# A change to a kernel

A Trainium2 kernel in raw Bass. Each change is traced through the code before it is run; then its result is given, and at the end why.

## The inputs

From the reference program:

~~~python
D_MODEL = 1024
BATCH = 1
SEQ = 4096
DEPTH = 1
DEC_BATCH = 1
DEC_SEQ = 32
PAST_LEN = 4096
CHUNK = 64
D_MIX = D_MODEL
D_A = D_MIX // 2
D_B = D_MIX - D_A
CONV_A = 3
CONV_B = 31
RMS_EPS = 1e-6
LN_EPS = 1e-5
D_IN = 4 * D_A + 3 * D_B
SPLITS = [D_A, 2 * D_A, 3 * D_A, 4 * D_A, 4 * D_A + D_B, 4 * D_A + 2 * D_B]
kernel_name = "hybrid_shortconv_conformerconv_stream_step"
_drawn_inputs = setup_inputs
def setup_inputs(seed: int = 0) -> dict:
    key = jax.random.key(seed)
    ks = jax.random.split(key, 14)
    f32 = jnp.float32
    return {
        "x_prompt": jax.random.normal(ks[0], (BATCH, SEQ, D_MODEL), f32),
        "x_sample": jax.random.normal(ks[1], (DEC_BATCH, DEC_SEQ, D_MODEL), f32),
        "state_conv_a": jax.random.normal(ks[2], (DEPTH, DEC_BATCH, CONV_A - 1, D_A), f32),
        "state_conv_b": 0.5 * jax.random.normal(ks[3], (DEPTH, DEC_BATCH, CONV_B - 1, D_B), f32),
        "norm_g": 1.0 + 0.02 * jax.random.normal(ks[4], (DEPTH, D_MODEL), f32),
        "w_in": jax.random.normal(ks[5], (DEPTH, D_MODEL, D_IN), f32) * D_MODEL ** -0.5,
        "conv_a_w": jax.random.normal(ks[6], (DEPTH, CONV_A, D_A), f32) * CONV_A ** -0.5,
        "conv_b_w": jax.random.normal(ks[7], (DEPTH, CONV_B, D_B), f32) * CONV_B ** -0.5,
        "conv_b_bias": 0.02 * jax.random.normal(ks[8], (DEPTH, D_B), f32),
        "ln_b_g": 1.0 + 0.02 * jax.random.normal(ks[9], (DEPTH, D_B), f32),
        "ln_b_b": 0.02 * jax.random.normal(ks[10], (DEPTH, D_B), f32),
        "w_out": jax.random.normal(ks[11], (DEPTH, D_MIX, D_MODEL), f32) * D_MIX ** -0.5,
        "final_norm_g": 1.0 + 0.02 * jax.random.normal(ks[12], (D_MODEL,), f32),
    }
def setup_inputs(seed=0):
    import zlib
    import numpy as np
    out = dict(_drawn_inputs(seed))
    spreads = {}
    factors = {'conv_b_bias': 6.37, 'ln_b_g': 8.0, 'ln_b_b': 8.0, 'final_norm_g': 2.888}
    for name, (base, spread) in spreads.items():
        noise = np.random.default_rng([zlib.crc32(name.encode()), seed]).standard_normal(out[name].shape)
        drawn = base * np.exp(spread * noise) if base else spread * noise
        out[name] = __import__('jax').numpy.asarray(drawn.astype(out[name].dtype))
    for name, factor in factors.items():
        out[name] = (out[name] * factor).astype(out[name].dtype)
    return out
~~~

## The kernel

This version passes the check below. Parts that the changes do not touch are left out, as marked.

~~~python
import concourse.bass as bass
from concourse import mybir
from contextlib import ExitStack
F32 = mybir.dt.float32
F32R = mybir.dt.float32r
I32 = mybir.dt.int32
ALU = mybir.AluOpType
ACT = mybir.ActivationFunctionType
P = 128
D = 1024
KC = D // P
DA = 512
JT = DA // P
SEQ, SAMPLE = 4096, 32
# ... lines 15 to 19 left out
TB = 460
# ... lines 21 to 24 left out
STAT_ROWS = TB // STAT_COLS
HALF = KC // 2
# ... lines 27 to 32 left out
UNITS = 5
PERIODS = UNITS * G14
# ... lines 35 to 53 left out
P1, P5, P6, P2, P7, P3, P4 = range(7)
# ... lines 55 to 113 left out
def tap_plan():
    todo = [(job, k) for job in range(JOBS) for k in range(KB)]
    before, after, end = {}, {}, {}
    for n in range(PERIODS):
        quota = tap_quota(n)
        before[n], after[n] = [], []
        for part, limit in ((before[n], min(4, quota)), (after[n], quota)):
            while todo and len(before[n]) + len(after[n]) < limit:
                job, k = todo[0]
                made = period_of("ga", job // JT, job % JT) + 1
# ... lines 124 to 132 left out
OB = 512
RT = OB // P
OBLOCKS = SEQ // OB
PAIRS = SEQ // (2 * P)
ACC_BANK, STAT_BANK, SQUARE_BANK = 6, 7, 6
# ... lines 138 to 141 left out
RAW_E, RAW_F, STAGE = 1, 2, 3
OUT_FORMS = [P1, P2, P3, P5, P7, P6, P4]
# ... lines 144 to 148 left out
def form_step(n):
    e, j = divmod(n - II - 1, FORM_PERIODS)
    return (e, j) if 0 <= e < JT and j < len(OUT_FORMS) else None
def form_done(e, j):
    return len(OUT_FORMS) * e + j + 1
def build_program(nc, A):
    ctx = ExitStack()
    with ctx:
        def sb(name, shape, dt=F32, scope=ctx):
            return scope.enter_context(nc.sbuf_tensor(name, shape, dt))
# ... lines 159 to 162 left out
        def sem(name):
            return ctx.enter_context(nc.semaphore(name))
# ... lines 165 to 182 left out
        minus_half = sb("minus_half", [P, 1])
        eps = sb("rms_eps", [P, 1])
# ... lines 185 to 191 left out
        ssq = sb("half_row_mean_sq", [P, 4])
        mean_sq = sb("row_mean_sq_eps", [P, 4])
        rstd = sb("rstd", [P, 2])
# ... lines 195 to 201 left out
        spread = sb("rstd_spread", [P, TB + 4], F32, early)
# ... lines 203 to 215 left out
        oa = sb("out_a", [P, JT, OB])
# ... lines 217 to 230 left out
        ps = ctx.enter_context(nc.psum_tensor("ps", [P, 8, 512], F32))
# ... lines 232 to 355 left out
        ln = sem("ln_steps")
# ... lines 357 to 359 left out
        ln_cols_sum = sem("ln_columns_summed")
        ln_cols_var = sem("ln_columns_var")
        ln_cols_rstd = sem("ln_columns_rstd")
# ... lines 363 to 369 stand in the diff
        h_sq = sem("h_halves_squared")
        h_part = sem("h_mean_square_parts")
        h_rstd = sem("h_rstd")
# ... lines 373 to 389 left out
        def wait_tile(eng, n, t):
# ... lines 391 to 394 left out
            else:
                eng.wait_ge(product_done, product(n, P4))
        def wait_evacuated(eng, n, t):
            if kind(n) == "zz" or t in (0, 2):
                eng.wait_ge(act_made, ACT_AT[n, TILE_QUARTER[t]])
            else:
                eng.wait_ge(dve_made, DVE_AT[n, F2[kind(n)] + ("1" if t == 1 else "2")])
# ... lines 402 to 471 left out
        def ln_event(L, step):
            at = {"centre": 1, "squares": 3, "normalised": 4}
            if L == 0:
                return at.get(step, 6)
            return 6 + 5 * (L - 1) + at.get(step, 5)
# ... lines 477 to 480 left out
        def wait_out_a(eng, m):
            if m == 0:
                eng.wait_ge(oa_first_in, 16)
            else:
                eng.wait_ge(oa_in, 16 * (m // 2 + 1))
        def out_a(m):
            if m == 0:
                return oa_first[:, :, 0:P], oa_first[:, :, P:2 * P]
            at = 2 * P * (m % 2)
            return oa[:, :, at:at + P], oa[:, :, at + P:at + 2 * P]
        def out_b(m):
            at = 2 * P * (m % 2)
            rows = cb[m // 2 % 2]
            return rows[:, :, at:at + P], rows[:, :, at + P:at + 2 * P]
        def form_at(m, i):
            return 7 * m + i
        def form_part(m, i, part, f32=False):
            place = (FORMS_F32 if f32 else FORMS)[form_at(m, i) % FORM_PLACES]
            return place[:, part, :].rearrange("p (e t) -> p e t", e=JT)
        def wait_form_free(eng, m, i):
            f = form_at(m, i)
            if f >= FORM_PLACES:
                eng.wait_ge(out_done, f - FORM_PLACES + 1)
            elif f < 5:
                eng.wait_ge(half_done, 52 + f)
# ... lines 506 to 538 stand in the diff
            chan = lambda t: t.rearrange("(j p) k -> p j k", p=P)
            consts = [(wb[:, :, :], chan(A["conv_b_w"])), (wa[:, :, :], chan(A["conv_a_w"])),
# ... lines 541 to 567 left out
            def spread_rstd(w, b):
# ... lines 569 to 573 left out
                sp.dma_start(spread[:, 0:TB], rstd_d[:, at:at + TB].to_broadcast([P, TB])).then_inc(x_spread, 16)
# ... lines 575 to 651 left out
            def spill(n):
# ... lines 653 to 655 left out
                def stored(first):
                    part = sets[:, s, first:first + blocks, :].rearrange("p b t -> p (b t)")
# ... lines 658 to 694 left out
            def first_loads(g, c):
# ... lines 696 to 701 left out
                if g == 11 and c in (0, 2):
                    if c == 0:
# ... lines 704 to 706 left out
                        sp.wait_ge(ln, ln_event(0, "squares"))
# ... lines 708 to 719 left out
            def load_x_rows(m):
                if m >= 2:
                    sp.wait_ge(y_out[m % 2], 32 * (m // 2))
                if m == PAIRS:
# ... lines 724 to 727 left out
            def store_y(m, t):
                sp.wait_ge(y_done, 2 * m + t + 1)
# ... lines 730 to 737 stand in the diff
                sp.wait_ge(ln, ln_event(L - 1, "gated"))
                w = ln_width(L)
# ... lines 740 to 747 stand in the diff
            for r in range(4):
                src = A["xT"][0, :, r // 2].rearrange("p (k t) -> p k t", t=TB)
# ... lines 750 to 766 left out
            sp.dma_start(spread[:, 0:TB], rstd_d[:, at:at + TB].to_broadcast([P, TB])).then_inc(first_rstd_in, 16)
# ... lines 768 to 821 left out
            for s in range(2):
                sp.wait_ge(spill_ab[s], ab_sent(PERIODS - 2 + s))
                sp.wait_ge(spill_dc[s], dc_sent(PERIODS - 2 + s))
# ... lines 825 to 830 left out
            sp.dma_start(fgain[:, :], A["final_norm_g"].to_broadcast([P, D])).then_inc(fg_in, 16)
            for m in range(PAIRS):
                L = m // 2
                for i in range(7):
# ... lines 835 to 845 left out
                    if t == 12 and L + 2 <= OBLOCKS:
                        load_zb(L + 2)
            for t in range(2):
                store_y(PAIRS - 1, t)
# ... lines 850 to 852 left out
            for s in range(2):
                sp.wait_ge(y_out[s], 16 * PAIRS)
        @block.gpsimd
        def _(pool):
            pool.memset(ones[:, :], 1.0).then_inc(ready0, 1)
            pool.memset(eps[:, :], RMS_EPS).then_inc(ready0, 1)
            pool.memset(ln_eps[:, :], LN_EPS).then_inc(ready0, 1)
            pool.memset(minus_half[:, :], -0.5).then_inc(ready0, 1)
            pool.memset(mean_w_f32[:, :], 1.0 / DA).then_inc(ready0, 1)
            pool.memset(ident[:, :], 0.0).then_inc(ready0, 1)
# ... lines 863 to 877 stand in the diff
                pool.tensor_tensor(mean_sq[rows, 0:1], ssq[rows, 0:1], eps[rows, :], ALU.add).then_inc(last_ms, 1)
                pool.wait_ge(last_ms, 1)
                pool.wait_ge(last_sq, 2)
                pool.tensor_tensor(mean_sq[rows, 2:3], ssq[rows, 1:2], mean_sq[rows, 0:1], ALU.add).then_inc(last_ms, 1)
                pool.wait_ge(last_ms, 2)
                pool.tensor_tensor(rstd[rows, 0:1], mean_sq[rows, 2:3], minus_half[rows, :], ALU.pow).then_inc(last_rstd, 1)
            def x_row_rstd(b, count):
# ... lines 885 to 889 left out
                pool.tensor_tensor(x_rs[0:STAT_ROWS, cols], x_var[0:STAT_ROWS, cols],
                                   minus_half[0:STAT_ROWS, :].to_broadcast([STAT_ROWS, STAT_COLS]),
                                   ALU.pow).then_inc(x_rstd, 1)
            def x_mean_square(w, b):
                cols = slice(STAT_COLS * b, STAT_COLS * (b + 1))
                pool.wait_ge(row_sq, 8 * (w - 1) + STAT_COLS * (b + 1))
                pool.tensor_tensor(x_var[0:STAT_ROWS, cols], x_sq_sum[0:STAT_ROWS, cols],
                                   eps[0:STAT_ROWS, :].to_broadcast([STAT_ROWS, STAT_COLS]), ALU.add).then_inc(x_ms, 1)
            def x_scale(w, e):
                pool.wait_ge(x_gain, 16 * (w - 1) + e + 1)
                pool.wait_ge(x_spread, 16 * stat_count(w, e // KC))
                part = st[:, e // HALF, e % HALF, :]
                pool.tensor_tensor(part, part, spread[:, 0:TB], ALU.mult).then_inc(x_scaled, 1)
# ... lines 903 to 914 left out
            def weight_sums(g):
# ... lines 916 to 922 left out
                pool.tensor_tensor(low(4), w21, w22, ALU.add).then_inc(w_sum, 1)
# ... lines 924 to 990 left out
            def last_quarter(n):
# ... lines 992 to 994 left out
                pool.tensor_tensor(sets[:, s, QC, :], sets[:, s, QC, :], sets[:, s, QD, :],
                                   ALU.add).then_inc(c22_made, 1)
            def sums(L):
                w, s = ln_width(L), L % 2
                pool.wait_ge(cb_in[s], cb_arrived(L))
                if L == 0:
                    pool.wait_ge(wr_out, 16 * FORM_STEPS)
                else:
                    pool.wait_ge(ln, ln_event(L - 1, "gated" if L == 1 else "squares"))
                pool.tensor_tensor(ta[:, :, 0:w], cb[s][:, 0:2, 0:w], cb[s][:, 2:4, 0:w],
                                   ALU.add).then_inc(ln_sum, 1)
                pool.wait_ge(ln_sum, 2 * L + 1)
                pool.tensor_tensor(ta[:, 0, 0:w], ta[:, 0, 0:w], ta[:, 1, 0:w], ALU.add).then_inc(ln_sum, 1)
            def sum_low(L):
                w = ln_width(L)
                pool.wait_ge(ln_sum_hi, L + 1)
                pool.tensor_tensor(ta_split[:, 0, 0:w], ta[:, 0, 0:w], ta_split[:, 1, 0:w].bitcast(F32),
                                   ALU.subtract).then_inc(ln_sum_lo, 1)
            def column_rstd(L):
                c = col_tiles(L)
                pool.wait_ge(ln_cols_var, L + 1)
                pool.tensor_tensor(rstd_cols[:, 0:c], var_cols[:, 0:c], minus_half[:, :].to_broadcast([P, c]),
                                   ALU.pow).then_inc(ln_cols_rstd, 1)
            def out_form_step(e, j):
# ... lines 1019 to 1021 left out
                made = ring_f32[:, STAGE, 1, :]
                of = {P1: b11, P2: b21, P3: b22, P5: made, P7: b12, P6: b11, P4: b21}[OUT_FORMS[j]]
                if j < 3:
                    pool.wait_ge(wr_in, 32 * (e + 1))
                else:
# ... lines 1027 to 1031 left out
                    x, y, op = {3: (b12, b11, ALU.subtract), 4: (b22, b12, ALU.subtract), 5: (b12, b11, ALU.add),
                                6: (b21, b11, ALU.subtract)}[j]
                    pool.tensor_tensor(of, x, y, op).then_inc(wr_sum, 1)
                    pool.wait_ge(wr_sum, JT * e + j - 2)
# ... lines 1036 to 1048 stand in the diff
                pool.tensor_tensor(sample_rows[:, part, 0:SAMPLE], (cb[0] if x else oa)[:, :, 0:SAMPLE],
                                   sample_rows[:, part, SAMPLE:2 * SAMPLE].bitcast(F32), ALU.subtract).then_inc(sample_lo, 1)
            x_row_rstd(0, 1)
            pool.wait_ge(first_row_sq, STAT_COLS)
            pool.tensor_tensor(x_var[0:STAT_ROWS, STAT_COLS:2 * STAT_COLS], x_sq_sum[0:STAT_ROWS, STAT_COLS:2 * STAT_COLS],
                               eps[0:STAT_ROWS, :].to_broadcast([STAT_ROWS, STAT_COLS]), ALU.add).then_inc(x_ms, 1)
# ... lines 1055 to 1079 left out
            for n in range(III, PERIODS):
# ... lines 1081 to 1086 left out
                if g == 5:
                    sum_low(0)
                for part in range(3):
                    for r in late_split(n, part):
                        late_low(r)
                    if part == 0 and g == 10:
                        column_rstd(0)
                if g == 4:
                    sums(0)
                if g == 13:
                    form_low(0, P1)
# ... lines 1098 to 1133 stand in the diff
            def first_square(r):
                act.wait_ge(first_x_in[r], 16)
                act.activation(first_squares[:, 2 * r:2 * r + 2, :], st[:, r // 2, 2 * (r % 2):2 * (r % 2) + 2, :],
                               ACT.Square, scale=RMS_SCALE).then_inc(first_sq, 1)
            def first_mean_square():
                act.wait_ge(first_stat, 1)
                act.activation(x_var[0:STAT_ROWS, 0:STAT_COLS], first_stats, ACT.Identity,
                               bias=eps[0:STAT_ROWS, :]).then_inc(x_ms, 1)
            def first_row_square(c):
                act.wait_ge(first_rows_in[c], 16)
                part = first_rows[0:STAT_ROWS, c, :]
                act.activation(part, part, ACT.Square, scale=RMS_SCALE,
# ... lines 1146 to 1151 left out
            def times_gain(w, e):
# ... lines 1153 to 1155 left out
                part = st[:, x, e % HALF, :]
                act.activation(part, part, ACT.Copy, scale=gain[:, k:k + 1]).then_inc(x_gain, 1)
# ... lines 1158 to 1166 left out
            def weight_high(g, p):
                if p < 2:
                    wait_chunks_free(act, g)
                    act.wait_ge(w_in[p][g % 2], 16 * (g // 2 + 1))
                    of = raw_weights(g, p)
                else:
                    act.wait_ge(w_sum, 4 * g + 2 * p - 2)
                    of = chunks(g, 2 * p, 2 * p + 2, True)[:, :, 1, :]
                act.activation(chunks(g, 2 * p, 2 * p + 2)[:, :, 0, :], of, ACT.Copy).then_inc(
# ... lines 1176 to 1186 left out
            def form_high(w, i):
# ... lines 1188 to 1192 left out
                for h in range(2):
                    k = slice(2 * h, 2 * h + 2)
                    of = xf_f32[:, i, HALF + 2 * h:HALF + 2 * h + 2, :] if src[2] is None else st[:, src[2], k, :]
                    act.activation(xf[:, i, k, :], of, ACT.Copy).then_inc(xf_hi, 1)
            def x8_high(r):
                act.wait_ge(x_scaled, 48 + 4 * (r // 2) + 4)
                act.wait_ge(product_done, product(III - 1, P1))
# ... lines 1200 to 1210 left out
            def copy(n, i, quarter, copied):
                bank = set_banks(n)[0 if i == P5 else 2]
                act.wait_ge(product_done, product(n, i))
                act.activation(sets[:, n % 2, quarter, :], ps[:, bank, 0:TB], ACT.Copy).then_inc(copied, 1)
            def gate_in_place(n):
# ... lines 1216 to 1218 left out
                for x, name in enumerate(act_ops(n)):
# ... lines 1220 to 1223 left out
                    else:
                        act.wait_ge(c22_made, n - II + 1)
                        src = ps[:, set_banks(n)[2], 0:TB] if name == "D" else q
                        if name == "D":
                            act.wait_ge(product_done, product(n, P4))
                        act.activation(q, src, FUNC[kind(n)]).then_inc(act_made, 1)
            def out_form_high(e, j):
                f = form_done(e, j) - 1
                need(act, wr_out, 16 * f)
                if j < 3:
                    act.wait_ge(wr_in, 32 * (e + 1))
                else:
                    act.wait_ge(wr_sum, JT * e + j - 2)
                of = {P1: ring_f32[:, RAW_E, 0, :], P2: ring_f32[:, RAW_F, 0, :], P3: ring_f32[:, RAW_F, 1, :],
                      P5: ring_f32[:, STAGE, 1, :], P7: ring_f32[:, RAW_E, 1, :], P6: ring_f32[:, RAW_E, 0, :],
# ... lines 1239 to 1254 stand in the diff
                    act.wait_ge(out_done, 7 * PAIRS - FORM_PLACES + 1)
                    act.wait_ge(oa_in, 16 * (OBLOCKS + 1))
                else:
                    act.wait_ge(ln, ln_event(OBLOCKS, "gated"))
                part = slice(JT * x, JT * (x + 1))
                act.activation(sample_rows[:, part, SAMPLE:2 * SAMPLE], (cb[0] if x else oa)[:, :, 0:SAMPLE],
                               ACT.Copy).then_inc(sample_hi, 1)
            def squares(L):
                w, s = ln_width(L), L % 2
                act.wait_ge(ln, ln_event(L, "centre"))
                act.activation(tb[:, :, 0:w], cb[s][:, 0:2, 0:w], ACT.Square).then_inc(ln_sq, 1)
                act.wait_ge(ln_mean, L + 1)
                act.activation(ta[:, :, 0:w], cb[s][:, 2:4, 0:w], ACT.Square).then_inc(ln_sq, 1)
            def sum_high(L):
                w = ln_width(L)
                act.wait_ge(ln_sum, 2 * L + 2)
                act.activation(ta_split[:, 1, 0:w], ta[:, 0, 0:w], ACT.Copy).then_inc(ln_sum_hi, 1)
# ... lines 1272 to 1276 left out
            def silus(L):
                w, s = ln_width(L), L % 2
                act.wait_ge(ln, ln_event(L, "normalised"))
                for j in range(JT):
                    act.activation(cb[s][:, j, 0:w], cb[s][:, j, 0:w], ACT.Silu, scale=ln_g[:, j:j + 1],
                                   bias=ln_b[:, j:j + 1]).then_inc(ln_silu, 1)
            def half_square(m, i):
                row, half = OUT_ADDS[i]
                act.wait_ge(h_add, added(m, i))
                if m == 0:
                    act.wait_ge(taps_done, KB * JOBS)
                need(act, h_sq, 4 * m + [P2, P7, P3, P4].index(i))
                act.activation(ps[:, SQUARE_BANK, :], h_part_of(m, i), ACT.Square, scale=RMS_SCALE,
                               accum_out=ssq[:, 2 * row + (half if row == 0 else 1 - half):
                                             2 * row + (half if row == 0 else 1 - half) + 1]).then_inc(h_sq, 1)
# ... lines 1292 to 1344 left out
            for n in range(II, III):
# ... lines 1346 to 1357 left out
                if begins:
                    form_high(unit(n), P3)
# ... lines 1360 to 1365 left out
                copy(n, P6, QB, copied_b)
                if begins:
                    form_high(unit(n), P4)
                if ends and w < 4:
                    form_high(w, P5)
# ... lines 1371 to 1382 stand in the diff
                g = n - III
                for r in late_split(n, 0):
                    late_high(r)
                if n == III:
                    gate_in_place(n - 1)
                if g == 5:
                    sum_high(0)
                if g == 12:
                    for r in late_split(n, 1):
                        late_high(r)
                    silus(0)
# ... lines 1394 to 1402 left out
                if g == 7:
                    squares(0)
                if g == 12:
                    form_high_of(0, P1)
            for m in range(PAIRS):
                for i in range(7):
                    if m == 0 and i == 0:
                        form_high_of(0, P5)
# ... lines 1411 to 1443 stand in the diff
            half_square(PAIRS - 1, P4)
            def sum_of_high(h):
                act.wait_ge(last_half, h + 1)
                act.wait_ge(last_h, 3 * h + 1)
                act.activation(last_x[:, DA * h:DA * (h + 1)], ps[SAMPLE:2 * SAMPLE, LAST_BANKS[h][1], :],
# ... lines 1449 to 1455 stand in the diff
                               scale=RMS_SCALE, accum_out=ssq[0:SAMPLE, h:h + 1]).then_inc(last_sq, 1)
            sum_of_high(0)
# ... lines 1458 to 1462 left out
            act.activation(last_gained[:, DA:], last_gained[:, DA:], ACT.Copy, scale=rstd[0:SAMPLE, 0:1]).then_inc(last_y, 1)
        @block.vector
        def _(dve):
            def first_sums():
                sq = first_squares
                for r in range(1, 4):
                    dve.wait_ge(first_sq, r + 1)
                    need(dve, first_sum, r - 1)
                    dve.tensor_tensor(sq[:, 0:2], sq[:, 0:2], sq[:, 2 * r:2 * r + 2], ALU.add).then_inc(first_sum, 1)
                dve.wait_ge(first_sum, 3)
                dve.tensor_tensor(sq[:, 0:1], sq[:, 0:1], sq[:, 1:2], ALU.add).then_inc(first_sum, 1)
            def first_x_scale(b, ks=range(KC)):
# ... lines 1475 to 1481 left out
                for k in ks:
# ... lines 1483 to 1486 left out
                    part = st[:, 2 * b + k // HALF, k % HALF, :]
                    dve.scalar_tensor_tensor(part, part, gain[:, k:k + 1], rs, ALU.mult, ALU.mult).then_inc(x01_scaled, 1)
            def first_x_low(b, rs):
                w = 2 if b else 1
                for r in rs:
                    dve.wait_ge(x01_hi, x01_parts(b, r))
                    k = w * r
                    dve.tensor_tensor(standing_x(b, 1, k, k + w), st[:, 2 * b + k // HALF, k % HALF:k % HALF + w, :],
                                      standing_x(b, 0, k, k + w).bitcast(F32), ALU.subtract).then_inc(x01_lo, 1)
# ... lines 1496 to 1519 left out
            def form_low(w, i):
                dve.wait_ge(xf_hi, 14 * (w - 1) + 2 * HI_ORDER.index(i) + 2)
                src = {P1: 0, P2: 1, P3: 3, P7: 2, P6: 0, P4: 1}.get(i)
                of = xf_f32[:, P5, HALF:, :] if i == P5 else st[:, src, :, :]
                dve.tensor_tensor(xf[:, i, HALF:, :], of, xf[:, i, 0:HALF, :].bitcast(F32),
                                  ALU.subtract).then_inc(xf_lo, 1)
# ... lines 1526 to 1631 left out
            def tap(job, k):
                uu, j = job // JT, job % JT
                w = ACC_W[uu]
                window, part = v[:, job % 2, k:k + w], acc_ps[:, 0:w]
# ... lines 1636 to 1639 left out
                if k == 0:
                    n = period_of("ga", uu, j)
                    after(n, dve_ops(n)[-1])
                    dve.wait_ge(pool_made, POOL_AT[n, {0: "zero", 4: "edge"}.get(uu, "v2")])
                    dve.tensor_scalar(part, window, wb[:, j, 0:1], bias_b[:, j:j + 1], ALU.mult,
                                      ALU.add).then_inc(taps_done, 1)
                else:
                    dve.scalar_tensor_tensor(dst, window, wb[:, j, k:k + 1], part, ALU.mult,
                                             ALU.add).then_inc(taps_done, 1)
# ... lines 1649 to 1651 left out
            def centre(L):
                w, s = ln_width(L), L % 2
                dve.wait_ge(ln_mean, L + 1)
                mean = ps[:, STAT_BANK, 0:w].unsqueeze(1).to_broadcast([P, JT, w])
                dve.tensor_tensor(cb[s][:, :, 0:w], cb[s][:, :, 0:w], mean, ALU.subtract).then_inc(ln, 1)
            def square_sums(L):
                w = ln_width(L)
                dve.wait_ge(ln_sq, 2 * L + 2)
                dve.tensor_tensor(tb[:, :, 0:w], tb[:, :, 0:w], ta[:, :, 0:w], ALU.add).then_inc(ln, 1)
                dve.wait_ge(ln, ln_event(L, "centre") + 1)
                dve.tensor_tensor(tb[:, 0, 0:w], tb[:, 0, 0:w], tb[:, 1, 0:w], ALU.add).then_inc(ln, 1)
            def normalise(L):
                w, s = ln_width(L), L % 2
                dve.wait_ge(ln_var, L + 1)
                rs = ps[:, STAT_BANK, 0:w].unsqueeze(1).to_broadcast([P, JT, w])
                dve.tensor_tensor(cb[s][:, :, 0:w], cb[s][:, :, 0:w], rs, ALU.mult).then_inc(ln, 1)
            def first_gate():
                dve.wait_ge(zb_in, 32)
                dve.wait_ge(ln_silu, 4)
                for h, part in enumerate((ta, tb[:, :, :])):
                    js = slice(2 * h, 2 * h + 2)
                    dve.tensor_tensor(cb0[:, js, :], cb0[:, js, :], part, ALU.mult).then_inc(ln, 1)
            def gate(L):
                w, s = ln_width(L), L % 2
# ... lines 1676 to 1699 stand in the diff
            first_x_scale(0, [0])
            for k in range(1, KC):
# ... lines 1702 to 1759 left out
            for n in range(III, PERIODS):
# ... lines 1761 to 1767 left out
                if n - III in first_ln:
                    first_ln[n - III](0)
# ... lines 1770 to 1776 stand in the diff
                to = h_part_of(m, i)
                dve.wait_ge(out_done, added(m, i))
                if i in (P1, P5, P6, P4):
                    dve.wait_ge(x_rows_in[m % 2], 32 * (m // 2 + 1))
                else:
# ... lines 1782 to 1788 stand in the diff
                dve.scalar_tensor_tensor(rows, rows, rstd[:, t:t + 1], fgain[:, :], ALU.mult, ALU.mult).then_inc(y_done, 1)
            def last_sums():
                dve.wait_ge(x_rows_in[0], 32 * (PAIRS // 2) + 16)
                for h in range(2):
# ... lines 1793 to 1795 left out
                    dve.tensor_tensor(to, ps[0:SAMPLE, cross, :], last_x[:, half], ALU.add).then_inc(last_h, 1)
                    dve.wait_ge(last_half, h + 1)
                    dve.wait_ge(last_h, 3 * h + 1)
                    dve.tensor_tensor(to, ps[0:SAMPLE, main, :], to, ALU.add).then_inc(last_h, 1)
                    dve.wait_ge(last_high, h + 1)
                    dve.wait_ge(last_h, 3 * h + 2)
                    dve.tensor_tensor(to, to, last_x[:, half], ALU.add).then_inc(last_h, 1)
# ... lines 1803 to 1805 left out
                    dve.tensor_tensor(last_gained[:, half], last_rows[:, half], fgain[0:SAMPLE, half],
                                      ALU.mult).then_inc(last_g, 1)
# ... lines 1808 to 1814 stand in the diff
                        add_product(m, i - 1)
                    elif m:
# ... lines 1817 to 1832 stand in the diff
            last_sums()
            dve.wait_ge(last_g, 1)
            dve.wait_ge(last_rstd, 1)
            dve.tensor_scalar(last_gained[:, 0:DA], last_gained[:, 0:DA], rstd[0:SAMPLE, 0:1], None,
                              ALU.mult).then_inc(last_y, 1)
        @block.tensor
        def _(pe):
# ... lines 1840 to 1880 left out
            def strassen_product(n, i):
                q = 7 * (n - II) + i
                b3, b2, b1 = set_banks(n)
# ... lines 1884 to 1937 left out
            def mean(L):
# ... lines 1939 to 1979 left out
            for n in range(III, PERIODS):
                if n == III + 7:
                    pe.wait_ge(mean_w_ready, 1)
                    pe.wait_ge(taps_done, KB * 4 * JT)
                    mean(0)
# ... lines 1985 to 1989 left out
                late_tile(n, 1)
            def out_weights(i, e):
# ... lines 1992 to 2006 stand in the diff
                terms = []
                for e in range(JT):
                    cols = slice(P * e, P * (e + 1))
                    terms.append((place[:, 0, cols], place[:, 1, cols], *out_weights(i, e)))
                split_product(ps[:, bank_of_product(m, i), :], terms, i in (P1, P5, P2), True,
                              i not in (P1, P5, P2)).then_inc(out_done, 1)
            def sample_product(h):
                cross, main = LAST_BANKS[h]
                parts = [(e, i, e) for e in range(JT) for i in ((P1, P5) if h else (P1,))]
                parts += [(JT + e, P3 if h else P2, e) for e in range(JT)]
                for x, (row, i, e) in enumerate(parts):
                    mm = pe.matmul(ps[0:SAMPLE, cross, :], sample_rows[:, row, SAMPLE:2 * SAMPLE], out_weights(i, e)[1],
                                   start=x == 0, stop=x == len(parts) - 1)
                mm.then_inc(last_cross, 1)
                for x, (row, i, e) in enumerate(parts):
                    mm = pe.matmul(ps[0:2 * SAMPLE, main, :], sample_rows[:, row, 0:2 * SAMPLE], out_weights(i, e)[0],
                                   start=x == 0, stop=x == len(parts) - 1)
                mm.then_inc(last_half, 1)
            for m in range(PAIRS):
                for i in range(7):
                    if ln_now(m, i, "mean"):
                        mean(m // 2 + 1)
                    if ln_now(m, i, "columns"):
                        column_sums(m // 2 + 1)
                    if ln_now(m, i, "spread"):
# ... lines 2032 to 2038 stand in the diff
def kernel(**inputs):
    import numpy as _np
# ... lines 2041 to 2083 left out
~~~

## The check

Each version is built for the chip and then run in the instruction-level simulator with its race detector on. The run must end, and the outputs must be finite and agree with the reference within bounds. A version can fail by a data race, a semaphore race, a deadlock, NaN or inf, wrong values, a read of memory that it has not written, or a refusal by the build. The simulator fills memory that was never written with NaN and refuses most reads of bytes that still belong to an earlier tile.

## Change 1, to the kernel above

~~~diff
--- before.py
+++ after.py
@@ -363,7 +363,8 @@
         ln_silu = sem("ln_silu")
         sums_made = sem("out_in_form_sums")
         form_hi = sem("out_in_form_hi")
-        form_lo = sem("out_in_form_lo")
+        raw_lo = sem("out_in_raw_lo")
+        sum_lo = sem("out_in_sum_lo")
         out_done = sem("out_products")
         x_rows_in = [sem(f"x_rows_in_{s}") for s in range(2)]
         h_add = sem("h_added")
@@ -506,33 +507,28 @@
             elif f < 7:
                 eng.wait_ge(half_done, 4 * G14)
             else:
-                eng.wait_ge(form_lo, form_at(0, P1) + 1)
-                eng.wait_ge(sums_made, 4)
+                eng.wait_ge(raw_lo, 1)
+                eng.wait_ge(sums_made, 3)
+        def raw_low_made(m, i):
+            return 3 * m + {P1: 1, P2: 2, P4: 3}[i]
+        def sum_made(m, i):
+            return 4 * m + {P5: 1, P6: 2, P7: 3, P3: 4}[i]
         def added(m, i):
             return 7 * m + i + 1
-        def out_banks(m):
-            return (2, 0, 1) if m % 2 else (5, 4, 3)
         def bank_of_product(m, i):
-            b1, b3, b2 = out_banks(m)
-            return {P5: b3, P3: b3, P2: b2}.get(i, b1)
+            return {P5: 4, P3: 4, P2: 3}.get(i, 2 if m % 2 else 5)
+        def sum_bank(x):
+            return ps[:, x, :].rearrange("p (e t) -> p e t", e=JT)
         def h_part_of(m, i):
             row, half = OUT_ADDS[i]
             return hrow[m % 2][:, row, DA * half:DA * (half + 1)]
+        LN_SLOT = {"sums": 1, "sum_low": 3, "mean": 4, "centre": 4, "squares": 5, "square_sums": 6, "columns": 8,
+                   "spread": 10, "normalise": 10, "silus": 11, "gate": 12}
         def ln_slot(L, step):
-            if L == 1:
-                return {"sums": 1, "sum_low": 3, "mean": 4, "centre": 4, "squares": 5, "square_sums": 6, "columns": 7,
-                        "spread": 8, "normalise": 9, "silus": 10, "gate": 11}[step]
-            return {"mean": 1, "centre": 2, "squares": 3, "square_sums": 4, "columns": 5, "spread": 7,
-                    "normalise": 9, "silus": 10, "gate": 11}.get(step)
+            return 5 if L == 1 and step in ("mean", "centre") else LN_SLOT[step]
         def ln_now(m, i, step):
             L = m // 2 + 1
             return L <= OBLOCKS and ln_slot(L, step) == 7 * (m % 2) + i
-        def sums_now(m, i, step):
-            if m < 2 and ln_slot(1, step) == 7 * m + i:
-                return 1
-            if m // 2 + 2 <= OBLOCKS and 7 * (m % 2) + i == {"sums": 11, "sum_low": 13}[step]:
-                return m // 2 + 2
-            return None
         block = ctx.enter_context(nc.Block())
         @block.sync
         def _(sp):
@@ -730,8 +726,8 @@
                 sp.dma_start(rows_of(2 * m + t, "y"), hrow[m % 2][:, t, :]).then_inc(y_out[m % 2], 16)
             def load_cb(L):
                 if L >= 2:
-                    sp.wait_ge(form_lo, form_at(2 * L - 3, P4) + 1)
-                    sp.wait_ge(sums_made, 4 * (2 * L - 3) + 4)
+                    sp.wait_ge(raw_lo, raw_low_made(2 * L - 3, P4))
+                    sp.wait_ge(sums_made, sum_made(2 * L - 3, P3))
                 w = ln_width(L)
                 sp.dma_start(cb[L % 2][:, :, 0:w], columns_of(conv_d, L, w)).then_inc(cb_in[L % 2], 16)
             def load_zb(L):
@@ -740,8 +736,8 @@
                 sp.dma_start(zb[:, :, 0:w], columns_of(zb_d, L, w)).then_inc(zb_in, 16)
             def load_out_a(L):
                 if L >= 1:
-                    sp.wait_ge(form_lo, form_at(2 * L - 1, P1) + 1)
-                    sp.wait_ge(sums_made, 4 * (2 * L - 1) + 4)
+                    sp.wait_ge(raw_lo, raw_low_made(2 * L - 1, P1))
+                    sp.wait_ge(sums_made, sum_made(2 * L - 1, P7))
                 first = 2 * P if L == 0 else 0
                 w = ln_width(L)
                 sp.dma_start(oa[:, :, first:w], columns_of(outa_d, L, w)[:, :, first:]).then_inc(oa_in, 16)
@@ -863,15 +859,16 @@
             pool.wait_ge(ready0, 6)
             pool.affine_select(out=ident[:, :], in_=ident[:, :], compare_op=ALU.not_equal, fill=1.0,
                                base=0, pattern=[[-1, P]], channel_multiplier=1).then_inc(ready0, 1)
-            def row_rstd(m, t):
-                pool.wait_ge(h_sq, 4 * m + 1 + t)
-                part, total = mean_sq[:, t:t + 1], mean_sq[:, 2 + t:3 + t]
-                pool.tensor_tensor(part, ssq[:, 2 * t:2 * t + 1], eps[:, :], ALU.add).then_inc(h_part, 1)
-                pool.wait_ge(h_sq, 4 * m + 3 + t)
-                pool.wait_ge(h_part, 2 * (2 * m + t) + 1)
-                pool.tensor_tensor(total, ssq[:, 2 * t + 1:2 * t + 2], part, ALU.add).then_inc(h_part, 1)
-                pool.wait_ge(h_part, 2 * (2 * m + t) + 2)
-                pool.tensor_tensor(rstd[:, t:t + 1], total, minus_half[:, :], ALU.pow).then_inc(h_rstd, 1)
+            def row_rstd(m):
+                two = lambda a: a.to_broadcast([P, 2])
+                part, total = mean_sq[:, 0:2], mean_sq[:, 2:4]
+                pool.wait_ge(h_sq, 4 * m + 2)
+                pool.tensor_tensor(part, ssq[:, 0:4:2], two(eps[:, :]), ALU.add).then_inc(h_part, 1)
+                pool.wait_ge(h_sq, 4 * m + 4)
+                pool.wait_ge(h_part, 2 * m + 1)
+                pool.tensor_tensor(total, ssq[:, 1:4:2], part, ALU.add).then_inc(h_part, 1)
+                pool.wait_ge(h_part, 2 * m + 2)
+                pool.tensor_tensor(rstd[:, :], total, two(minus_half[:, :]), ALU.pow).then_inc(h_rstd, 1)
             def last_row_rstd():
                 rows = slice(0, SAMPLE)
                 pool.wait_ge(last_sq, 1)
@@ -1036,13 +1033,10 @@
                 pool.wait_ge(wr_hi, form_done(e, j))
                 pool.tensor_tensor(low, of, high, ALU.subtract).then_inc(wr_lo, 1)
             def form_low(m, i):
-                f = form_at(m, i)
-                pool.wait_ge(form_hi, f + 1)
-                if i in (P5, P6):
-                    pool.wait_ge(sums_made, 4 * m + (2 if i == P5 else 3))
-                of = {P1: out_a(m)[0], P2: out_b(m)[0], P4: out_b(m)[1]}.get(i)
-                pool.tensor_tensor(form_part(m, i, 1), form_part(m, i, 1, True) if of is None else of,
-                                   form_part(m, i, 0).bitcast(F32), ALU.subtract).then_inc(form_lo, 1)
+                pool.wait_ge(form_hi, form_at(m, i) + 1)
+                of = {P1: out_a(m)[0], P2: out_b(m)[0], P4: out_b(m)[1]}[i]
+                pool.tensor_tensor(form_part(m, i, 1), of, form_part(m, i, 0).bitcast(F32),
+                                   ALU.subtract).then_inc(raw_lo, 1)
             def sample_low(x):
                 pool.wait_ge(sample_hi, x + 1)
                 part = slice(JT * x, JT * (x + 1))
@@ -1098,36 +1092,24 @@
             for m in range(PAIRS):
                 for i in range(7):
                     if m and i == 0:
-                        row_rstd(m - 1, 0)
-                        form_low(m, P7)
-                        row_rstd(m - 1, 1)
+                        row_rstd(m - 1)
                     if m == 0 and i == 0:
-                        form_low(0, P5)
-                        form_low(0, P6)
                         form_low(0, P2)
-                        form_low(0, P7)
-                    if i == 1:
-                        form_low(m, P3)
+                    if ln_now(m, i, "sums"):
+                        sums(m // 2 + 1)
+                    if ln_now(m, i, "columns"):
+                        column_rstd(m // 2 + 1)
                     if i == 2:
                         form_low(m, P4)
-                    if m + 1 < PAIRS:
-                        if i == 4:
-                            form_low(m + 1, P1)
-                        if i == 5:
-                            form_low(m + 1, P5)
-                        if i == 6:
-                            form_low(m + 1, P6)
-                            form_low(m + 1, P2)
-                    if ln_now(m, i, "columns"):
-                        column_rstd(m // 2 + 1)
-                    if sums_now(m, i, "sums") is not None:
-                        sums(sums_now(m, i, "sums"))
-                    if sums_now(m, i, "sum_low") is not None:
-                        sum_low(sums_now(m, i, "sum_low"))
+                    if ln_now(m, i, "sum_low"):
+                        sum_low(m // 2 + 1)
+                    if m + 1 < PAIRS and i == 4:
+                        form_low(m + 1, P1)
+                    if m + 1 < PAIRS and i == 6:
+                        form_low(m + 1, P2)
             sample_low(0)
             sample_low(1)
-            for t in range(2):
-                row_rstd(PAIRS - 1, t)
+            row_rstd(PAIRS - 1)
             last_row_rstd()
         @block.scalar
         def _(act):
@@ -1239,16 +1221,15 @@
                       P4: ring_f32[:, RAW_F, 0, :]}[OUT_FORMS[j]]
                 act.activation(ring[:, STAGE, 0, :], of, ACT.Copy).then_inc(wr_hi, 1)
             def form_high_of(m, i):
-                of = {P1: out_a(m)[0], P2: out_b(m)[0], P4: out_b(m)[1]}.get(i)
-                if of is None:
-                    act.wait_ge(sums_made, 4 * m + {P5: 1, P6: 2, P3: 3, P7: 4}[i])
-                    of = form_part(m, i, 1, True)
-                else:
-                    wait_form_free(act, m, i)
-                    if i == P1:
-                        wait_out_a(act, m)
-                    else:
-                        act.wait_ge(ln, ln_event(m // 2, "gated"))
+                wait_form_free(act, m, i)
+                if i in (P5, P6, P7, P3):
+                    act.wait_ge(sums_made, sum_made(m, P6 if i == P5 else i))
+                elif i == P1:
+                    wait_out_a(act, m)
+                else:
+                    act.wait_ge(ln, ln_event(m // 2, "gated"))
+                of = {P1: out_a(m)[0], P2: out_b(m)[0], P4: out_b(m)[1], P5: sum_bank(0), P7: sum_bank(0),
+                      P6: sum_bank(1), P3: sum_bank(1)}[i]
                 act.activation(form_part(m, i, 0), of, ACT.Copy).then_inc(form_hi, 1)
             def sample_high(x):
                 if x == 0:
@@ -1371,12 +1352,12 @@
                     form_high(w, P2)
                 squares_of_rows(n)
                 gains(n)
-                if form_step(n):
-                    out_form_high(*form_step(n))
                 wait_c_free(act, n)
                 copy(n, P7, QC, copied_c)
                 if ends and w < 4:
                     form_high(w, P6)
+                if form_step(n):
+                    out_form_high(*form_step(n))
             for r in late_split(III - 1, 2):
                 late_high(r)
             for n in range(III, PERIODS):
@@ -1411,33 +1392,33 @@
                         form_high_of(0, P6)
                         form_high_of(0, P2)
                         form_high_of(0, P7)
+                        form_high_of(0, P3)
                     if m and i == 0:
                         half_square(m - 1, P3)
                         half_square(m - 1, P4)
-                    if i == 0:
-                        form_high_of(m, P3)
                     if i == 1:
                         form_high_of(m, P4)
-                    if sums_now(m, i, "sum_low") is not None:
-                        sum_high(sums_now(m, i, "sum_low"))
-                    if ln_now(m, i, "squares"):
-                        squares(m // 2 + 1)
+                    if ln_now(m, i, "sum_low"):
+                        sum_high(m // 2 + 1)
                     if ln_now(m, i, "columns"):
                         column_var(m // 2 + 1)
                     if m + 1 < PAIRS and i == 4:
                         form_high_of(m + 1, P1)
-                    if i == 5:
-                        half_square(m, P2)
+                    if ln_now(m, i, "silus"):
+                        silus(m // 2 + 1)
                     if m + 1 < PAIRS and i == 5:
                         form_high_of(m + 1, P5)
                         form_high_of(m + 1, P6)
+                    if i == 5:
+                        half_square(m, P2)
+                    if ln_now(m, i, "squares"):
+                        squares(m // 2 + 1)
                     if i == 6:
                         half_square(m, P7)
                     if m + 1 < PAIRS and i == 6:
                         form_high_of(m + 1, P2)
                         form_high_of(m + 1, P7)
-                    if ln_now(m, i, "silus"):
-                        silus(m // 2 + 1)
+                        form_high_of(m + 1, P3)
             sample_high(0)
             sample_high(1)
             half_square(PAIRS - 1, P3)
@@ -1449,7 +1430,7 @@
                                ACT.Copy).then_inc(last_high, 1)
             def last_square(h):
                 act.wait_ge(last_h, 3 * h + 3)
-                act.wait_ge(h_rstd, 2 * PAIRS)
+                act.wait_ge(h_rstd, PAIRS)
                 act.wait_ge(h_sq, 4 * PAIRS)
                 need(act, last_sq, h)
                 act.activation(ps[0:SAMPLE, SQUARE_BANK, :], last_rows[:, DA * h:DA * (h + 1)], ACT.Square,
@@ -1676,24 +1657,36 @@
                 dve.wait_ge(zb_in, 32 + 16 * L)
                 dve.wait_ge(ln_silu, 4 * L + 4)
                 dve.tensor_tensor(cb[s][:, :, 0:w], cb[s][:, :, 0:w], zb[:, :, 0:w], ALU.mult).then_inc(ln, 1)
-            def form_sums(m, names):
+            def high_made(m, i):
+                dve.wait_ge(form_hi, form_at(m, i) + 1)
+            def first_sums_of(m):
+                (a11, a21), a22 = out_a(m), out_b(m)[1]
+                if m:
+                    high_made(m - 1, P3)
+                    dve.wait_ge(sum_lo, sum_made(m - 1, P3))
+                else:
+                    wait_evacuated(dve, PERIODS - 2, 0)
+                    wait_evacuated(dve, PERIODS - 2, 1)
+                wait_out_a(dve, m)
+                dve.wait_ge(ln, ln_event(m // 2, "gated"))
+                dve.tensor_tensor(sum_bank(0), a21, a22, ALU.add).then_inc(sums_made, 1)
+                dve.wait_ge(sums_made, sum_made(m, P5))
+                dve.tensor_tensor(sum_bank(1), sum_bank(0), a11, ALU.subtract).then_inc(sums_made, 1)
+            def low_of(m, i, x):
+                high_made(m, i)
+                dve.tensor_tensor(form_part(m, i, 1), sum_bank(x), form_part(m, i, 0).bitcast(F32),
+                                  ALU.subtract).then_inc(sum_lo, 1)
+            def first_lows_of(m):
                 a11, a21 = out_a(m)
-                a12, a22 = out_b(m)
-                made = lambda i: form_part(m, i, 1, True)
-                for i in names:
-                    wait_form_free(dve, m, i)
-                    if i == P5:
-                        wait_out_a(dve, m)
-                        dve.wait_ge(ln, ln_event(m // 2, "gated"))
-                        dve.tensor_tensor(made(P5), a21, a22, ALU.add).then_inc(sums_made, 1)
-                    if i == P6:
-                        dve.wait_ge(sums_made, 4 * m + 1)
-                        dve.tensor_tensor(made(P6), made(P5), a11, ALU.subtract).then_inc(sums_made, 1)
-                    if i == P3:
-                        dve.wait_ge(sums_made, 4 * m + 2)
-                        dve.tensor_tensor(made(P3), a12, made(P6), ALU.subtract).then_inc(sums_made, 1)
-                    if i == P7:
-                        dve.tensor_tensor(made(P7), a11, a21, ALU.subtract).then_inc(sums_made, 1)
+                low_of(m, P5, 0)
+                dve.wait_ge(sum_lo, sum_made(m, P5))
+                dve.tensor_tensor(sum_bank(0), a11, a21, ALU.subtract).then_inc(sums_made, 1)
+                low_of(m, P6, 1)
+            def last_lows_of(m):
+                dve.wait_ge(sum_lo, sum_made(m, P6))
+                dve.tensor_tensor(sum_bank(1), out_b(m)[0], sum_bank(1), ALU.subtract).then_inc(sums_made, 1)
+                low_of(m, P7, 0)
+                low_of(m, P3, 1)
             first_ln = {7: centre, 8: square_sums, 11: normalise}
             first_sums()
             weights_low(0)
@@ -1770,7 +1763,7 @@
                 if n - III == 12:
                     first_gate()
                 if n - III == 13:
-                    form_sums(0, [P5, P6])
+                    first_sums_of(0)
                 if n - III != 12:
                     taps(TAPS_AFTER[n])
             def add_product(m, i):
@@ -1782,7 +1775,7 @@
                     dve.wait_ge(h_add, added(m, {P2: P1, P7: P5, P3: P6}[i]))
                 dve.tensor_tensor(to, ps[:, bank_of_product(m, i), :], to, ALU.add).then_inc(h_add, 1)
             def finish_rows(m, t):
-                dve.wait_ge(h_rstd, 2 * m + t + 1)
+                dve.wait_ge(h_rstd, m + 1)
                 if m == 0:
                     dve.wait_ge(fg_in, 16)
                 rows = hrow[m % 2][:, t, :]
@@ -1808,7 +1801,8 @@
             empty_banks(PERIODS - 1)
             finish(PERIODS - 1)
             taps(TAPS_LEFT)
-            form_sums(0, [P3, P7])
+            first_lows_of(0)
+            last_lows_of(0)
             for m in range(PAIRS):
                 for i in range(7):
                     if i:
@@ -1817,16 +1811,19 @@
                         add_product(m - 1, P4)
                     if m and i in (1, 2):
                         finish_rows(m - 1, i - 1)
-                    if ln_now(m, i, "centre"):
-                        centre(m // 2 + 1)
-                    if ln_now(m, i, "square_sums"):
-                        square_sums(m // 2 + 1)
                     if ln_now(m, i, "normalise"):
                         normalise(m // 2 + 1)
                     if ln_now(m, i, "gate"):
                         gate(m // 2 + 1)
                     if m + 1 < PAIRS and i == 5:
-                        form_sums(m + 1, [P5, P6, P3, P7])
+                        first_sums_of(m + 1)
+                        first_lows_of(m + 1)
+                    if ln_now(m, i, "centre"):
+                        centre(m // 2 + 1)
+                    if m + 1 < PAIRS and i == 6:
+                        last_lows_of(m + 1)
+                    if ln_now(m, i, "square_sums"):
+                        square_sums(m // 2 + 1)
             add_product(PAIRS - 1, P4)
             for t in range(2):
                 finish_rows(PAIRS - 1, t)
@@ -1992,15 +1989,18 @@
                 tile = wf4[:, e] if i == P4 else wf[:, i, e]
                 return tile[:, 0, :], tile[:, 1, :]
             def out_product(m, i):
-                pe.wait_ge(form_lo, form_at(m, i) + 1)
+                if i in (P1, P2, P4):
+                    pe.wait_ge(raw_lo, raw_low_made(m, i))
+                else:
+                    pe.wait_ge(sum_lo, sum_made(m, i))
                 if m == 0:
                     pe.wait_ge(wf_in[i], 16 * JT)
-                if m < 2 and i in (P1, P5, P2):
-                    wait_evacuated(pe, *{(0, P1): (PERIODS - 3, 1), (0, P5): (PERIODS - 3, 0), (0, P2): (PERIODS - 1, 1),
-                                         (1, P1): (PERIODS - 1, 0), (1, P5): (PERIODS - 2, 0),
-                                         (1, P2): (PERIODS - 2, 1)}[m, i])
-                elif i == P1:
-                    pe.wait_ge(h_add, added(m - 2, P4))
+                if m == 0 and i in (P1, P5, P2):
+                    wait_evacuated(pe, *{P1: (PERIODS - 3, 1), P5: (PERIODS - 3, 0), P2: (PERIODS - 1, 1)}[i])
+                elif m == 1 and i == P1:
+                    wait_evacuated(pe, PERIODS - 1, 0)
+                elif i in (P1, P5, P2):
+                    pe.wait_ge(h_add, added(m - 2, P4) if i == P1 else added(m - 1, P3 if i == P5 else P2))
                 if i in (P6, P7, P3, P4):
                     pe.wait_ge(h_add, added(m, {P6: P1, P7: P6, P3: P5, P4: P7}[i]))
                 place = FORMS[form_at(m, i) % FORM_PLACES]
@@ -2032,7 +2032,7 @@
                         column_spread(m // 2 + 1)
                     out_product(m, i)
             pe.wait_ge(sample_lo, 2)
-            pe.wait_ge(h_add, added(PAIRS - 2, P4))
+            pe.wait_ge(h_add, added(PAIRS - 1, P3))
             sample_product(0)
             pe.wait_ge(ln, ln_event(OBLOCKS, "normalised"))
             sample_product(1)
~~~

### Trace

1. Hunks, in order.
- Semaphores: `form_lo` is split into `raw_lo` and `sum_lo`.
- Helpers: the last branch of `wait_form_free`, `raw_low_made`, `sum_made`, `bank_of_product` (P5/P3 bank 4, P2 bank 3, others bank 5 or 2), `sum_bank`, the `LN_SLOT` table.
- SP: waits of `load_cb` and `load_out_a`.
- Pool: `row_rstd` takes two columns at once; `form_low` keeps only P1, P2, P4; the m loop is reordered.
- ACT: `form_high_of` reads banks 0/1; `out_form_high` moves; the m loop is reordered; `last_square` waits `PAIRS`.
- DVE: `first_sums_of`, `low_of`, `first_lows_of`, `last_lows_of`; `finish_rows`.
- PE: `out_product` and sample waits.

2. Counts of `raw_lo`. Pool order: `form_low(0, P1)` at g 13, P2 at m=0 i=0, P4 at i=2, P1 of m=1 at i=4, P2 of m=1 at i=6, then P4 of m=1 in m=1. That is 1, 2, 3, 4, 5, 6, matching `3 * m + {P1: 1, P2: 2, P4: 3}`. In m=15 only P4 is made, giving 48.

3. Counts of `sums_made` and `sum_lo`. DVE makes the sums P5, P6, P7, P3 and the lows P5, P6, P7, P3. Both match `sum_made`: m=0 gives 1..4, m=7 gives 29..32, m=15 gives 61..64.

4. Count of `form_hi`. `high_made` needs increments in the order P1, P5, P6, P2, P7, P3, P4. ACT issues P1 at period III+12, then P5, P6, P2, P7, P3 at m=0 i=0, P4 at i=1; afterwards P1 (i=4), P5, P6 (i=5), P2, P7, P3 (i=6), P4 (next i=1). Order holds.

5. Do ACT and DVE ever meet in bank 0 or 1? The Trainium skill's page "PSUM — Partial Sum Buffer" says ScalarE and VectorE accesses to one bank × quadrant collide, two reads included.
- DVE writes bank 0 (P5), waits `sum_made(m, P5)`, reads bank 0 and writes bank 1 (P6). ACT's P5 copy waits for P6, not P5, so the DVE read of bank 0 is over.
- DVE's P5 low waits `form_hi` of P5, so ACT has left bank 0. ACT meanwhile reads bank 1 for P6.
- DVE waits its own P5 low, then writes P7 to bank 0. Its P6 low waits ACT's P6 copy. ACT's P7 copy reads bank 0 while DVE is in bank 1.
- DVE waits the P6 low, writes P3 to bank 1, then reads bank 0 after ACT's P7 copy; ACT reads bank 1 after `sums_made` P3. The P3 low waits ACT's P3 copy.
- Next m: `high_made(m - 1, P3)` and `sum_lo` of P3 cover both banks. No overlap remains.

6. Who owned banks 0 and 1 before? The old map gives (1,P5) bank 0 with `(PERIODS - 2, 0)` and (1,P2) bank 1 with `(PERIODS - 2, 1)`. `first_sums_of(0)` waits exactly these two, and runs at period 69, one later. The new product map uses only 2, 3, 4, 5.

7. Operand rules. Each new DVE op has at most one PSUM input; outputs to PSUM are fp32, [128, 4, 128], 2 KiB, one bank. Pool reads only `out_a`/`out_b`, both SBUF. The operand orders match the old ones: P6 = P5 − a11, P3 = a12 − P6, P7 = a11 − a21.

8. Form places. Formerly DVE waited for free places; now ACT calls `wait_form_free` for all seven, and DVE writes part 1 only after `form_hi`. For places behind f=7, the readers of `oa_first` are the P1 high and low, P5, P6 and P7; `raw_lo` 1 and `sums_made` 3 cover them, and P3 reads no out_a. `FORM_PLACES` is not printed, but must be at least 8 for that branch to be reached.

9. Can the new ACT waits lock? With 8 places, P3 of m+1 (f=7m+12) needs out_done 7m+5, i.e. P7 of m. At m i=6 that product's own waits are for forms of m and h_add of P6, and at m=0 for `wf_in`. P4 of m+1 needs 7m+6, P3 of m. Both are independent of the blocked forms.

10. PE banks. Bank 4: P5 of m waits `added(m-1, P3)`; P3 of m waits P5's add. Bank 3: P2 waits `added(m-1, P2)`. Bank 5/2: P1 waits `added(m-2, P4)`. m=0 uses evacuations of 5, 4, 3; m=1 P1 uses `(PERIODS - 1, 0)`, bank 2; m=1 P5 and P2 fall to h_add 6 and 4. DVE adds P3 at i=6 before `last_lows_of`, which depends on ACT, not on PE's next P5. No cycle.

11. Layer-norm slots, m even: Pool sums (1), sum_high/low (3), PE mean and DVE centre (4, or 5 for L=1), ACT squares (5), DVE square_sums (6). ACT at i=5 copies P5 and P6 first; DVE runs `first_lows_of` needing just these, then, for L=1, centre, which squares awaits. For L=1 PE mean stands before product 5 and needs only slot-3 work. At i=6 DVE's `last_lows_of` needs ACT's P7 and P3 copies; ACT before them needs centre and h_add of P7, both already issued.

12. m odd: columns (8), spread and normalise (10), silus (11), gate (12). Gate stands before `first_sums_of(m + 1)`, which waits "gated". ACT's silus now follow the P1 copy of m+1, which awaits `oa_in`. Could SP be held in `load_zb(L + 2)`, waiting for this gate? It runs at t 12; a cycle needs `load_out_a(L + 1)` after it. Lines 835 to 845 are left out, so that call's slot is unseen; the old version needed it by ACT slot 11 too. Its waits (P1 low, P7 sum of 2L+1) are met by m=2L i=5.

13. SP reuse. cb readers of 2L−3 are P5, P3 (sums) and P2, P4 (high and low): covered by `raw_lo` P4 and `sums_made` P3. oa readers are P1, P5, P6, P7: covered by `raw_lo` P1 and `sums_made` P7.

14. `row_rstd`. Columns 0 and 2 were ready at h_sq 4m+1 and 4m+2, columns 1 and 3 at 4m+3 and 4m+4; the new waits are 4m+2 and 4m+4. `h_part` 2m+1, 2m+2 and `h_rstd` m+1 match. Overwrite of `rstd`: h_sq 4m+2 requires DVE's add of P7, issued after `finish_rows(m-1, 1)`, and its increment is on that queue; the last row's pow follows `last_sq`, behind `last_sums`. `ssq` for m+1 is written after h_add of P2, itself after DVE awaited `h_rstd`.

15. Sample. The old wait, m=14's P4, freed banks 5, 4, 3; now m=15 uses 4 and 3, and `added(PAIRS - 1, P3)` covers their adds. `LAST_BANKS` is left out; the old wait could not have covered 0, 1 or 2.

16. `out_form_high` moves behind the P7 copy and `form_high(w, P6)`. The Pool order between `out_form_step` and work the P7 product needs is left out; its semaphore counts do not change.

17. Weighing. No printed line yields a fault. The riskiest new access is ACT's read of bank 0 for P5 beside DVE; `act.wait_ge(sums_made, sum_made(m, P6 if i == P5 else i))` together with `high_made(m, i)` closes it. Residual risk is a deadlock through unseen SP or Pool order. The forecast is a pass.

Verdict before the run: it passes the check (chance of passing: 84 in 100).

### Result

The version passed the check. It also gave the right result on a Trainium2 chip.

## Why change 1 passed

A near version failed with a data race:

~~~text
PsumBankConflict: PSUM bank conflict (core 0): Activation READ(ps) and the earlier DVE READ(ps) both use PSUM bank 0, partitions 0-31, and nothing orders them: the earlier instruction is DVE instruction #976 and engine Activation is only synchronized with DVE instructions through #975.
Prior Instruction I-7483 : DVE TensorTensor wait:S[out_in_form_sums]>=1 out=[dt.float32@ps_set+512:[[4096, 128], [1, 512]]] in=[dt.float32@ps_set:[[4096, 128], [1, 512]], dt.float32@w_ring_f32_set+6144:[[9216, 128], [256, 4], [1, 128]]] op=AluOpType.subtract  update:S[out_in_form_sums]++1
[cut]
~~~

From that version to this one:

~~~diff
--- before.py
+++ after.py
@@ -1224,5 +1224,5 @@
                 wait_form_free(act, m, i)
                 if i in (P5, P6, P7, P3):
-                    act.wait_ge(sums_made, sum_made(m, i))
+                    act.wait_ge(sums_made, sum_made(m, P6 if i == P5 else i))
                 elif i == P1:
                     wait_out_a(act, m)
~~~

The easiest place to break is `sum_bank(0)` straight after the P5 sum. DVE's next instruction, the P6 sum, still reads bank 0, while ACT wants the same bank for its P5 copy. `act.wait_ge(sums_made, sum_made(m, P6 if i == P5 else i))` makes ACT wait for 4m+2, which that second DVE instruction posts on completion.

The near version waited `sum_made(m, i)`, so 1 for m = 0. Its message shows the collision: DVE #976 waits `S[out_in_form_sums]>=1`, reads `ps_set` (bank 0) with a second SBUF operand and writes `ps_set+512` (bank 1). That is the P6 subtract. ACT was ordered only through #975, likely the P5 add; the ACT instruction is not printed, but is likely the P5 copy.

Both accesses are reads. The rule is stated by the message and by the skill's PSUM page: two engines in one bank × quadrant conflict, reads against reads included.

The rest of the handover is closed by `high_made(m, i)` in `low_of`, the `sum_lo` waits before banks 0 and 1 are overwritten, and `high_made(m - 1, P3)` with `sum_lo` before the next pair. Pair 0 waits for both `PERIODS - 2` evacuations.

The trace in hindsight. The forecast was right. Step 5 decided it and named the very wait that separates the two versions.

Step 7 is false in "Pool reads only `out_a`/`out_b`": `form_low` also reads `form_part(m, i, 0).bitcast(F32)`. The finding is unaffected, because the P5, P6, P7 and P3 lows, which read PSUM, are on DVE.

The other recounts hold: `raw_lo` ends at 48, `sums_made` at 64, and the m = 1 product waits are 6 and 4.

Steps 8 and 9 rested on an unprinted `FORM_PLACES`, step 12 on the unseen SP order, step 15 on `LAST_BANKS`, and step 16 on the Pool order. The pass settles the deadlock doubts of steps 9, 12 and 16 for this build; the correct chip result is a separate observation.

To carry over. When intermediates move from SBUF into PSUM banks shared by ScalarE and VectorE, list every read of the bank as well as its write. A consumer must wait for every access of that bank × quadrant which the other engine issues before the handover, reads included, and not merely for the producing write; the other engine's later reads, such as the P5 low here, must in turn wait for the consumer.
